# A change to a kernel

A Trainium2 kernel in raw Bass. Each change is traced through the code before it is run; then its result is given, and at the end why.

## The inputs

From the reference program:

~~~python
D_MODEL = 1024
BATCH = 1
SEQ = 1024
DEPTH = 1
CHUNK = 64
S5_WIDTH = 512
S5_GROUP = 16
S5_GROUPS = S5_WIDTH // S5_GROUP
S5_STATE = 64
CONV_WIDTH = 512
CONV_K = 3
ATTN_HEADS = 8
HEAD_DIM = 64
ATTN_WIDTH = ATTN_HEADS * HEAD_DIM
Q_BLOCK = 128
N_BRANCH = 3
MIX_WIDTH = S5_WIDTH + CONV_WIDTH + ATTN_WIDTH
D_FF = 4 * D_MODEL
IN_WIDTH = S5_WIDTH + 3 * CONV_WIDTH + 3 * ATTN_WIDTH + ATTN_HEADS + N_BRANCH * D_MODEL
EPS = 1e-6
NEG_INF = -1e30
N_HEADS = 4
MIX_W = N_HEADS * HEAD_DIM
N_BRANCH_2 = 4
ATT_LEFT_CHUNKS = 8
ATT_BAND = (ATT_LEFT_CHUNKS + 1) * CHUNK
REL_MAX = 256
REL_SIZE = REL_MAX + CHUNK
NEG_BIG = -1e30
HG_BLOCK = 16
LOG_FLOOR = 1e-30
GM_BLOCK = 128
GM_GROUPS = N_HEADS
GM_GROUP_W = MIX_W // GM_GROUPS
CONV_W = 4
LRU_C = 8.0
FFN_HIDDEN = ((8 * D_MODEL // 3 + 255) // 256) * 256
IN_SIZES = [MIX_W] * 11 + [N_BRANCH_2 * D_MODEL]
IN_COLS = sum(IN_SIZES)
_first_inputs = second_inputs
_narrow_inputs = second_inputs
def setup_inputs(seed=0):
    out = dict(first_inputs(seed))
    for name, value in second_inputs(seed + 1).items():
        if name != "x":
            out[name + "_2"] = value
    return out
def setup_inputs(seed=0):
    import zlib
    import numpy as np
    out = dict(_drawn_inputs(seed))
    spreads = {}
    factors = {'b_gate': 8.0,
     's5_a_re': 8.0,
     's5_b_re': 3.307,
     's5_b_im': 3.329,
     's5_c_re': 3.293,
     's5_c_im': 3.295}
    for name, (base, spread) in spreads.items():
        noise = np.random.default_rng([zlib.crc32(name.encode()), seed]).standard_normal(out[name].shape)
        drawn = base * np.exp(spread * noise) if base else spread * noise
        out[name] = __import__('jax').numpy.asarray(drawn.astype(out[name].dtype))
    for name, factor in factors.items():
        out[name] = (out[name] * factor).astype(out[name].dtype)
    return out
~~~

## The kernel

This version passes the check below. Parts that the changes do not touch are left out, as marked.

~~~python
import math
from contextlib import ExitStack, contextmanager
import numpy as np
import concourse.bass as bass
from concourse import mybir
from concourse.alu_op_type import AluOpType as ALU
P = 128
L = 1024
D = 1024
KT = D // P
HALF = 512
HD = 64
# ... lines 13 to 46 left out
class Lane:
    def __init__(self, engine, sem, start):
# ... lines 49 to 51 left out
        self.unit = 1
        COUNTERS.append(self)
        engine.sem_inc(sem, start)
    def after(self, *marks):
        for m in marks:
            if m is not None:
                self.engine.wait_ge(m[0], m[1])
        return self.engine
    def then(self, *marks):
        return self.after((self.sem, self.n), *marks)
    def mark(self, instruction):
        instruction.then_inc(self.sem, self.unit)
        self.n = self.n + self.unit
        self.here += self.unit
        return (self.sem, self.n)
    def last(self):
        return (self.sem, self.n)
    def turn_ago(self, mark):
        return (self.sem, mark[1] - self.per)
class Count(Lane):
    def __init__(self, sem, unit=16):
        self.sem, self.unit = sem, unit
        COUNTERS.append(self)
        self.n = self.here = self.per = 0
@contextmanager
def loop(nc, turns, per):
    start = {c: c.n for c in per}
    fixed = {c: c.n for c in COUNTERS if c not in per}
    with nc.Fori(0, turns) as i:
        for c in per:
            c.n, c.here, c.per = start[c] + i * per[c], 0, per[c]
        yield i
        assert all(c.here == per[c] for c in per), [(c.sem.name, c.here) for c in per]
        assert all(c.n is fixed[c] for c in fixed), [c.sem.name for c in fixed if c.n is not fixed[c]]
    for c in per:
        c.n, c.per = start[c] + turns * per[c], 0
def build(nc, t, out):
    COUNTERS.clear()
    with ExitStack() as ctx:
        _build(nc, ctx, t, out)
def _build(nc, ctx, t, out):
    def sb(at, name, shape, dt=F32, line=LINE):
        fill = -(-(-nc.sbuf_base // 32) * 32) % line // 4
        if 4 * math.prod(shape[1:]) >= line and fill:
            at.enter_context(nc.sbuf_tensor(name + "_fill", [P, fill], F32))
        return at.enter_context(nc.sbuf_tensor(name, shape, dt))
    def twins(at, name, shape):
        with ExitStack() as first:
            plain = sb(first, name, shape)
        return plain, sb(at, name + "_r", shape, F32R)
    def sem(name):
        return ctx.enter_context(nc.semaphore(name))
    def scratch(name, shape):
        return nc.dram_tensor(name, shape, F32, kind="Internal").ap()
    proj1, proj2 = scratch("proj1", (N1, P, L)), scratch("proj2", (N2, P, L))
    mixed1 = scratch("mixed1", (12, P, L))
    mixed2 = scratch("mixed2", (8, P, L))
    x0, x1, x2, x3 = (scratch(n, (KT, P, L)) for n in ("x0", "x1", "x2", "x3"))
    hidden1, hidden2 = scratch("hidden1", (FF1 // P, P, L)), scratch("hidden2", (HID2 // P, P, L))
    sums1, sums2 = scratch("sums1", (FF1 // P // 2, P, 2, L)), scratch("sums2", (HID2 // P // 2, P, 2, L))
    fox_cum = scratch("fox_cum", (FOX_HEADS, L))
    fox_log = scratch("fox_log", (P, L * FOX_HEADS // P))
    s5_u = scratch("s5_u", (4 * P, T, CH))
    V = Lane(nc.vector, sem("vector"), 1024)
    A = Lane(nc.scalar, sem("scalar"), 1024)
    G = Lane(nc.gpsimd, sem("gpsimd"), 1024)
    PE = Lane(nc.tensor, sem("tensor"), 1024)
    load = Count(sem("load"))
    store = Count(sem("store"))
    loads = [Count(sem(f"load{n}")) for n in range(2)]
    stores = [Count(sem(f"store{n}")) for n in range(2)]
    outs = [Count(sem(f"out{n}")) for n in range(2)]
    x_in_sem = [Count(sem(f"x_in{n}")) for n in range(KT)]
    u_in = [Count(sem(f"u_in{n}")) for n in range(4)]
    s5_in = Count(sem("s5_in"))
    dl_in = Count(sem("dl_in"))
    lru_in = Count(sem("lru_in"))
    hg_in = [Count(sem(f"hg_in{n}")) for n in range(2)]
    glu_in = [Count(sem(f"glu_in{n}")) for n in range(2)]
    qk_in = Count(sem("qk_in"))
    v_in = Count(sem("v_in"))
    x0_out = Count(sem("x0_out"))
    bias_load = [Count(sem(f"bias{n}")) for n in range(2)]
    hid_out = [Count(sem(f"hid_out{n}")) for n in range(4)]
    hid_sum = Count(sem("hid_sum"))
    hid_in = [[Count(sem(f"hid_in{m}{n}")) for n in range(KT)] for m in range(2)]
    SP = nc.sync
    background = []
    class Woven:
        def __init__(self, tiles, n_tiles, points):
# ... lines 142 to 148 stand in the diff
        def point(self, n):
            self.passed += n
            self.upto(self.base + int((self.aim - self.base) * min(self.passed, self.points) / self.points))
        def again(self, points, kept=0):
            self.base, self.passed, self.points, self.aim = self.done, 0, points, self.n_tiles - kept
        def beside(self, us):
            self.ahead += us / TILE_US
            whole = int(self.ahead)
            self.ahead -= whole
            self.upto(self.done + whole)
        def whole(self):
# ... lines 160 to 166 stand in the diff
        def evicted(self, evict, *block):
            if self.holds:
# ... lines 169 to 179 stand in the diff
                for _ in self.tiles:
                    raise AssertionError("tiles left over")
            background.pop()
    def blocks_settled(hold):
        for b in background:
            b.settle()
            b.holds = hold
    def point(n=1):
        for b in background:
            b.point(n)
    def barrier():
        marks = [x.last() for x in (V, A, G, PE, load, store, *loads, *stores)]
        if not background:
            marks += [x.last() for x in (*pair_read, *outs)] + [(s_mm, used["units"] + 2)]
        for e in (nc.vector, nc.scalar, nc.gpsimd, nc.sync):
            for s, n in marks:
                e.wait_ge(s, n)
    vec = sb(ctx, "vec", [P, NVEC], line=32)
    tok = sb(ctx, "tok", [P, 2 * L // P])
    ident = sb(ctx, "ident", [P, P])
    causal = sb(ctx, "causal", [P, P])
    ones = sb(ctx, "ones", [P, P])
    raw = sb(ctx, "w_raw", [P, 2, KT * P])
    whi = sb(ctx, "w_hi", [P, 2, KT * P], F32R)
    wlo = sb(ctx, "w_lo", [P, 2, KT * P], F32R)
    pair = [ctx.enter_context(nc.psum_tensor(f"pair{i}", [P, L], F32)) for i in range(2)]
    wide = ctx.enter_context(nc.psum_tensor("wide", [P, L], F32))
    bank = [ctx.enter_context(nc.psum_tensor(f"bank{i}", [P, HALF], F32)) for i in (6, 7)]
    act_hi = sb(ctx, "act_hi", [P, KT, L], F32R)
    act_lo = sb(ctx, "act_lo", [P, KT, L], F32R)
    rs, rs_r = twins(ctx, "rs", [P, L])
    def col(name, i):
        at = VEC[name][0]
        return vec[:, at + i:at + i + 1]
    vec_ready = load.mark(SP.dma_start(vec[:], t["vec"]))
    G.mark(G.then().memset(ident[:], 0.0))
    G.mark(G.then().affine_select(out=ident[:], in_=ident[:], compare_op=ALU.not_equal, fill=1.0, base=0,
                                  pattern=[[-1, P]], channel_multiplier=1))
    G.mark(G.then().memset(causal[:], 0.0))
    G.mark(G.then().affine_select(out=causal[:], in_=causal[:], compare_op=ALU.is_ge, fill=-1e30, base=0,
                                  pattern=[[-1, P]], channel_multiplier=1))
    ones_ready = G.mark(G.then().memset(ones[:], 1.0))
    s_raw = [sem("raw0"), sem("raw1")]
    s_whi = sem("whi")
    s_split = sem("split")
    s_mm = sem("mm")
    for s, e in ((s_whi, nc.scalar), (s_split, nc.gpsimd), (s_mm, nc.tensor)):
        e.sem_inc(s, 2)
    used = {"units": 0, "blocks": 0}
    def split_unit(b, slot, fills, pieces=1):
# ... lines 230 to 241 stand in the diff
        SP.dma_start(raw[:, slot, :], t["stream"][b]).then_inc(s_raw[slot], 16)
    for n in range(2):
        fetch_unit(n, n)
    def first_split():
        split_unit(0, 0, 1)
        fetch_unit(2, 0)
    def products(i, base, per_turn, n_out, tiles, rhs, evict, ahead=False, own=None):
        packed = n_out * tiles == 8 * per_turn
        for o in range(n_out):
            at = (used["blocks"] + o) % 2
            reads, out_pair = pair_read[at], pair[at]
            for k in range(tiles):
                n = o * tiles + k if packed else 8 * o + k
                w, slot = n % 8, (base + n // 8) % 2
                b = i * per_turn + (base + n // 8)
                if w == 0:
                    if not ahead and (own is None or n // 8 + 1 < own):
                        split_unit(b + 1, 1 - slot, i * (per_turn // 2) + ((base + n // 8 + 1) // 2 + 1))
                    if own is None or n // 8 + 1 < own:
                        fetch_unit(b + 3, 1 - slot)
                    nc.tensor.wait_ge(s_split, b + 3)
                if k == 0:
                    nc.tensor.wait_ge(reads.sem, reads.n)
                hi, lo = rhs(o, k)
                w_hi, w_lo = (x[:, slot, w * P:(w + 1) * P] for x in (whi, wlo))
                for n_pass, (wt, a) in enumerate(((w_hi, hi), (w_hi, lo), (w_lo, hi))):
                    for h in range(2):
                        last = nc.tensor.matmul(out_pair[:, h * HALF:(h + 1) * HALF], wt, a[:, h * HALF:(h + 1) * HALF],
                                                start=k == 0 and n_pass == 0, stop=k == tiles - 1 and n_pass == 2)
                if w == 7 or (not packed and k == tiles - 1):
                    last.then_inc(s_mm, 1)
                    ready = (s_mm, b + 3)
                elif k == tiles - 1:
                    ready = PE.mark(last)
                if ahead and (w == 7 or (not packed and k == tiles - 1)):
                    split_unit(b + 2, slot, i * (per_turn // 2) + ((base + n // 8 + 2) // 2 + 1))
                yield
            if background and own is None:
                background[-1].evicted(evict, i, o, out_pair, ready, reads.mark)
            else:
                evict(i, o, out_pair, ready, reads.mark)
    def stage(turns, per_turn, n_out, tiles, rhs, evict, per=None, ahead=False):
        if ahead:
            b = used["units"] + 1
            split_unit(b, b % 2, b // 2 + 1)
        if turns == 1:
            for _ in products(0, used["units"], per_turn, n_out, tiles, rhs, evict):
                pass
        else:
            assert per_turn % 2 == 0 and n_out % 2 == 0
            per = dict(per or {})
            per.update({c: n_out // 2 for c in pair_read})
            with loop(nc, turns, per) as i:
                for _ in products(i, used["units"], per_turn, n_out, tiles, rhs, evict, ahead):
                    pass
        advance(turns * per_turn, turns * n_out)
    def advance(units, blocks):
        used["units"] += units
        used["blocks"] += blocks
    pair_read = [Count(sem(f"pair_read{n}"), 1) for n in range(2)]
    for c in pair_read:
        nc.vector.sem_inc(c.sem, 1)
        c.n = 1
    def act_rhs(o, k):
        return act_hi[:, k, :], act_lo[:, k, :]
    def split_act(src, hi, lo, mark):
        a = A.mark(A.after(mark).copy(hi, src))
        return V.mark(V.after(a).tensor_tensor(lo, src, hi.bitcast(F32), ALU.subtract))
    def row_sums(sq, k, tiles, mark):
        PE.after(mark)
        for h in range(2):
            last = nc.tensor.matmul(wide[:, h * HALF:(h + 1) * HALF], ones[:], sq[:, h * HALF:(h + 1) * HALF],
                                    start=k == 0, stop=k == tiles - 1)
        return PE.mark(last)
    def token_sums(sq, mark, groups):
        g = groups.shape[-1]
        PE.after(mark)
        for j in range(L // P):
            last = nc.tensor.matmul(wide[:, j * g:(j + 1) * g], sq[:, j * P:(j + 1) * P], groups, start=True, stop=True)
        return PE.mark(last)
    def spread_inv_sqrt(rstd, scale, mark, g=1, rows=False, between=None):
# ... lines 323 to 345 left out
    class TwoBlocks:
        def __init__(self, tiles, rhs, split=False, final=False, called=False, home=None):
# ... lines 348 to 353 left out
        def tile(self, o, h, k):
            b = self.base + o
            slot, half = b % 2, slice(h * HALF, (h + 1) * HALF)
            reads, out = pair_read[self.pairs[o]], pair[self.pairs[o]][:, half]
            if not self.begun:
                self.begun = True
                if not self.split and not self.called:
                    split_unit(b + 1, 1 - slot, (b + 1) // 2 + 1, 4 if b else 1)
                if not self.final:
                    fetch_unit(b + 3, 1 - slot)
            if k == 0 and h == 0:
                nc.tensor.wait_ge(s_split, b + 3)
                nc.tensor.wait_ge(reads.sem, reads.n)
            hi, lo = self.rhs(o, k)
            w_hi, w_lo = (x[:, slot, k * P:(k + 1) * P] for x in (whi, wlo))
# ... lines 369 to 381 left out
        def split_home(self, o):
            b = self.base + o
            slot = b % 2
            hi, lo = self.home[:, 2 * o, :], self.home[:, 2 * o + 1, :]
            nc.scalar.wait_ge(s_raw[slot], 16 * (b // 2 + 1))
            nc.scalar.copy(hi, raw[:, slot, :]).then_inc(s_whi, 1)
            nc.gpsimd.wait_ge(s_whi, b + 3)
            nc.gpsimd.tensor_tensor(lo, raw[:, slot, :], hi.bitcast(F32), ALU.subtract).then_inc(s_split, 1)
            if o == 0:
                fetch_unit(b + 2, slot)
# ... lines 392 to 405 left out
    def half_root(n, ps, scale, mark, rows=None):
# ... lines 407 to 445 left out
        added, split, done = {}, {}, {0: [], 1: []}
# ... lines 447 to 526 left out
    def to_dram(dst, row, buf, n=2):
        def evict(i, o, psum, ready, read):
            slot = o % 2
            stored = outs[slot].last()
            done = read(V.after(ready, stored).tensor_tensor(buf[:, slot, :], psum[:], rs[:], ALU.mult))
            SP.wait_ge(*done)
            outs[slot].mark(SP.dma_start(dst[i * n + (row + o)], buf[:, slot, :]))
# ... lines 534 to 546 left out
        done = free
# ... lines 548 to 795 left out
    def s5(first_two, first_evicts, w, stored):
        RE, IM = 0, 1
        with ExitStack() as keep:
# ... lines 799 to 889 left out
            with ExitStack() as at:
# ... lines 891 to 904 left out
                for k in range(KT):
                    g = col("g_pre_mix", k)
                    a = A.mark(A.after(arrived[k]).activation(act_hi[:, k, :], x[:, k, :], ACT.Copy, scale=g))
                    split = V.mark(V.after(a).scalar_tensor_tensor(act_lo[:, k, :], x[:, k, :], g,
# ... lines 909 to 1224 left out
    def hgrn(constants, stored):
# ... lines 1226 to 1228 left out
        with ExitStack() as at:
# ... lines 1230 to 1268 left out
            def decays(i, ln):
                q, vi, g, kf, b = sets[i]
                V.mark(V.then(ln).tensor_tensor(f[:], f[:], b[:], ALU.add))
                for w in background:
# ... lines 1273 to 1489 left out
        for mark in freed:
# ... lines 1491 to 1653 left out
        stage(3, 2, 2, KT, rhs, evict, per={A: 2, G: 2}, ahead=True)
        last_square = []
        bridge(TwoBlocks(KT, act_rhs, split=True), tail_evict, y, squares, lambda k: late.hl[:, k, :].bitcast(F32), x_ready,
               late.square_row, gain, out_dram, next_gain, TwoBlocks(KT, act_rhs, called=True, home=late.hh), head_evict, last_square)
# ... lines 1658 to 1676 left out
    def mlp(late, x_dram, gain, out_dram, next_gain, act_gain, hidden, sums, groups, gated, head_evict=None):
# ... lines 1678 to 1735 left out
        w_free, sums_of, high_of, weights, done = {}, {}, {}, {}, {}
# ... lines 1737 to 1740 left out
        def ring(q, p):
            w = tiles_of(q) * P
            if p > 2:
                slot, at = (first + (p > 4)) % 2, (p - 3) % 2 * HALF
                return whi[:, slot, at:at + w], wlo[:, slot, at:at + w]
# ... lines 1746 to 1771 left out
        def quarters(q):
            u, w = first + 2 * q, tiles_of(q) * P
            r0, r1 = raw[:, u % 2, :], raw[:, (u + 1) % 2, :]
# ... lines 1775 to 1813 left out
        def weights_at(q, p):
# ... lines 1815 to 1829 left out
            elif p == 5:
# ... lines 1831 to 1835 left out
                nc.gpsimd.sem_inc(s_split, 2)
                nc.scalar.sem_inc(s_whi, 2)
# ... lines 1838 to 1880 left out
        nc.gpsimd.sem_inc(s_split, 2)
        nc.scalar.sem_inc(s_whi, 2)
# ... lines 1883 to 2075 left out
        def split_role(g, n, mark=None):
# ... lines 2077 to 2084 left out
        after = used["units"] + 2 * total
# ... lines 2086 to 2178 left out
    with ExitStack() as at:
# ... lines 2180 to 2192 left out
        def evict_u(n, slot, psum, ready, read):
            v = read(V.after(ready, outs[slot].last()).tensor_tensor(
                buf[:, slot, :].rearrange("p (j m) -> p j m", j=T), psum[:].rearrange("p (m j) -> p j m", j=T),
                rs[:].rearrange("p (m j) -> p j m", j=T), ALU.mult))
            SP.wait_ge(*v)
            outs[slot].mark(SP.dma_start(s5_u.rearrange("(n p) j m -> n p (j m)", p=P)[n], buf[:, slot, :]))
# ... lines 2199 to 2365 left out
~~~

## The check

Each version is built for the chip and then run in the instruction-level simulator with its race detector on. The run must end, and the outputs must be finite and agree with the reference within bounds. A version can fail by a data race, a semaphore race, a deadlock, NaN or inf, wrong values, a read of memory that it has not written, or a refusal by the build. The simulator fills memory that was never written with NaN and refuses most reads of bytes that still belong to an earlier tile.

## Change 1, to the kernel above

~~~diff
--- before.py
+++ after.py
@@ -142,7 +142,7 @@
             self.tiles, self.n_tiles, self.points = tiles, n_tiles, points
             self.done = self.passed = 0
             self.base, self.ahead, self.aim = 0, 0.0, n_tiles
-            self.holds, self.held, self.held_at = False, None, 0
+            self.holds, self.held, self.held_at, self.held_low = False, None, 0, None
         def __enter__(self):
             background.append(self)
             return self
@@ -160,7 +160,7 @@
             self.upto(self.done + (1 - self.done) % KT)
         def upto(self, n):
             while self.done < min(n, self.n_tiles):
-                if self.held and self.done == self.held_at + KT - 1:
+                if (self.held or self.held_low) and self.done == self.held_at + KT - 1:
                     self.settle()
                 next(self.tiles)
                 self.done += 1
@@ -169,11 +169,22 @@
                 self.held, self.held_at = (evict, *block), self.done
             else:
                 evict(*block)
+        def lowered(self, low, *unit):
+            if self.holds:
+                self.held_low = (low, *unit)
+                if not self.held:
+                    self.held_at = self.done
+            else:
+                low(*unit)
         def settle(self):
             if self.held:
                 evict, *block = self.held
                 self.held = None
                 evict(*block)
+            if self.held_low:
+                low, *unit = self.held_low
+                self.held_low = None
+                low(*unit)
         def __exit__(self, *failed):
             if not failed[0]:
                 self.upto(self.n_tiles)
@@ -230,12 +241,19 @@
         nc.scalar.wait_ge(s_raw[slot], 16 * fills)
         nc.scalar.wait_ge(s_mm, b + 1)
         nc.scalar.copy(whi[:, slot, :], raw[:, slot, :]).then_inc(s_whi, 1)
+        if pieces == 1 and background:
+            background[-1].lowered(low_unit, b, slot)
+            return
         nc.gpsimd.wait_ge(s_whi, b + 3)
         n = KT * P // pieces
         for at in range(0, KT * P, n):
             last = nc.gpsimd.tensor_tensor(wlo[:, slot, at:at + n], raw[:, slot, at:at + n],
                                            whi[:, slot, at:at + n].bitcast(F32), ALU.subtract)
         last.then_inc(s_split, 1)
+    def low_unit(b, slot):
+        nc.vector.wait_ge(s_whi, b + 3)
+        nc.vector.tensor_tensor(wlo[:, slot, :], raw[:, slot, :], whi[:, slot, :].bitcast(F32),
+                                ALU.subtract).then_inc(s_split, 1)
     def fetch_unit(b, slot):
         if not (isinstance(b, int) and b < 2):
             SP.wait_ge(s_split, b + 1)
~~~

### Trace

**Step 1, the diff in order.**
- `Woven.__init__`: adds `held_low`, initially None.
- `upto`: also settles on `held_low`, when `done == held_at + KT - 1`.
- `lowered`: new; stores `(low, b, slot)` while `holds` is set, and sets `held_at` only if no eviction is held. Otherwise it calls at once.
- `settle`: issues the held eviction, then the held low split.
- `split_unit`: with `pieces == 1` and a non-empty `background`, the residual for `wlo[:, slot, :]` leaves GpSimd and goes to `low_unit`. The ScalarE copy to `whi` and its `s_whi` increment stay.
- `low_unit`: VectorE waits `s_whi >= b + 3`, reads `raw` and `whi`, writes `wlo`, and increments `s_split` by 1.

**Step 2, legality of the new operation.** `tensor_tensor` on VectorE takes two SBUF inputs of [128, 1024] float32, `raw` and `whi.bitcast(F32)`, with an F32R output. `Operands.split_of` already writes an F32R low part from VectorE in the same form. All operands start at partition 0, so the two inputs share a start quadrant. No PSUM is involved and no buffer is added. Nothing here is refused.

**Step 3, bytes of `wlo`, `whi` and `raw` inside one weave.** Take unit 5 in slot 1. ScalarE waits `s_raw`, then `s_mm >= 6`. The counter starts at 2 and unit 3 brings it to 6, so the old user of slot 1 has finished. Then `whi` is written and `s_whi` becomes 8. VectorE waits `s_whi >= 8`, writes `wlo`, and `s_split` becomes 8. The tensor queue waits `s_split >= b + 3`, which is 8. The refill is `fetch_unit(7, 1)`, and it waits `s_split >= 8`. The waits cover all three buffers as long as the eighth count really is unit 5's.

**Step 4, when the held split is issued.** Tile w = 0 of unit b runs at `done = n` and holds unit b+1. If nothing else is held, `held_at = n`, and the settle comes at `done = n + 7`, before tile 7. The first tile of b+1 is at n+8, after the settle. If an eviction was held at n-1, `held_at` stays n-1 and the settle comes at n+6. An eviction held at tile 7 sets `held_at` anew, but by then the low split has gone. Neither call overwrites an unsettled entry. `__exit__` must still settle its last one; its middle lines stay as they were, and the last tile of each unit passes the settle test anyway.

**Step 5, can the hold block a queue?** At w = 0, `fetch_unit(b + 3, 1 - slot)` puts SP behind `s_split >= b + 4`, the count of unit b+1. Before, the GpSimd operation was already issued. Now the VectorE operation may be issued up to seven tiles later. A VectorE instruction issued in that gap that waits for a DMA placed on SP after the fetch would close a cycle: VectorE waits for SP, and SP waits for the low split behind it in VectorE's queue. The evictions themselves do not do this: `V.after(ready, stored)` names a store from an earlier block, issued on SP before this fetch. Whether `hgrn` loads within a held stretch, and where `blocks_settled(True)` stands, is left out. The cycle stays possible but is not shown.

**Step 6, who increments `s_split`.** Previously every printed increment was on GpSimd: `e.sem_inc(s, 2)`, the tail of `split_unit`, `split_home`, and the `sem_inc(s_split, 2)` in `mlp`. One queue gave the residuals' counts in unit order. Now VectorE gives them for weave units, while GpSimd still gives those outside a weave, those that `TwoBlocks` splits with `pieces` 4 and those of `split_home`. Is the count of unit b still ordered before that of b+1 where the engine changes?

**Step 7, entry to a weave by hand.** Let unit b be split by GpSimd before the weave starts, as the first tile of `products` requires: it waits `s_split >= b + 3` and itself splits only b+1. That tile puts unit b+1 on VectorE. The waits are:
- GpSimd, unit b: `s_whi >= b + 3`, then +1.
- ScalarE, unit b+1: `s_raw`, and `s_mm >= b + 2`, met by the matmuls of unit b-1.
- VectorE, unit b+1: `s_whi >= b + 4`, then +1.

None of these waits for GpSimd's low split of b. `s_raw` does not either: `fetch_unit(b + 1)` waits `s_split >= b + 2`, the count of unit b-1. With b = 4, `s_split` stands at 6. If GpSimd is behind with unit 4, VectorE's unit 5 raises it to 7. The tensor queue's `s_split >= 7` then passes while `wlo` slot 0 is unfinished. SP's `fetch_unit(6, 0)`, also waiting for 7, may overwrite `raw` slot 0 while GpSimd reads it.

**Step 8, leaving a weave.** In reverse, VectorE holds unit b and GpSimd takes b+1. GpSimd waits only `s_whi >= b + 4`, and ScalarE's wait is again for unit b-1. VectorE has long evictions in its queue, so GpSimd can get there first.

**Step 9, does something else order the two engines?** `barrier()` waits on marks of V and G. A later V mark follows the low split in VectorE's FIFO queue, but `low_unit` has no mark of its own. GpSimd's residual in `split_unit` also only increments `s_split`, so a G mark covers it only if a later G operation is awaited. The code around each entry and exit is mostly left out, so a cover at every change of engine cannot be excluded. No line of the split protocol supplies one.

**Step 10, weighing.** Buffers and operands close. The riskiest point is the shared counter `s_split`: a single value can be reached by an increment from VectorE or from GpSimd, and the printed waits do not order them. That would be met at the first change of engine, ahead of the possible SP/VectorE cycle in the held stretch. The forecast is a semaphore race, with a hang next and a pass possible if hidden marks happen to order every transition.

Verdict before the run: it fails with a semaphore race (chance of passing: 32 in 100).

### Result

The version failed with a semaphore race.

~~~text
SemaphoreRace: DVE (I-484) increments semaphore 160:split from 5 to 6 and is not ordered after SP (I-422)'s wait for it >= 5, which can be met by Pool (I-420) (incremented it to 5) and also by this update: on hardware the wait may pass after either.
~~~

## Trying a fix

Steps 6 and 7 found this fault. SP's `fetch_unit(4, 0)` waits `s_split >= 5`, unit 2's count by Pool (I-420); the DVE update (I-484) from 5 to 6 is unit 3's in `low_unit`, with no wait on unit 2. Each increment must follow its predecessor, including at the return to GpSimd in `split_unit` and `split_home`.

~~~diff
--- before.py
+++ after.py
@@ -246,4 +246,5 @@
             return
         nc.gpsimd.wait_ge(s_whi, b + 3)
+        nc.gpsimd.wait_ge(s_split, b + 2)
         n = KT * P // pieces
         for at in range(0, KT * P, n):
@@ -253,4 +254,5 @@
     def low_unit(b, slot):
         nc.vector.wait_ge(s_whi, b + 3)
+        nc.vector.wait_ge(s_split, b + 2)
         nc.vector.tensor_tensor(wlo[:, slot, :], raw[:, slot, :], whi[:, slot, :].bitcast(F32),
                                 ALU.subtract).then_inc(s_split, 1)
@@ -405,4 +407,5 @@
             nc.scalar.copy(hi, raw[:, slot, :]).then_inc(s_whi, 1)
             nc.gpsimd.wait_ge(s_whi, b + 3)
+            nc.gpsimd.wait_ge(s_split, b + 2)
             nc.gpsimd.tensor_tensor(lo, raw[:, slot, :], hi.bitcast(F32), ALU.subtract).then_inc(s_split, 1)
             if o == 0:
~~~

Unit b starts at count b + 2 and ends at b + 3, so waiting for b + 2 orders every new increment after those that earlier waits counted, across both changes of engine. The waits add no count and no space. The remaining risks are step 5's cycle between SP's early fetch and the held VectorE split, and a left-out place in `mlp` whose hand-made increments do not follow unit order. A pass is somewhat more likely than not. Chance of passing: 60 in 100.

The patched version failed with a data race.

~~~text
RaceCondition: Single-core race (core 0)
READ(hg_reset) without proper synchronization with prior op WRITE(hg_reset) which is Pool instruction #247, but this READ is only synchronized with Pool instructions through #225.
Prior Instruction I-18320 :  PL Memset wait:S[gpsimd]>=1227 out=[dt.float32@hg_reset_set:[[1024, 128], [1, 1024]]] mode=Const constant=1065353216  update:S[gpsimd]++1
Current Instruction I-19056 : DVE TensorScalarPtr wait:S[vector]>=2444 out=[dt.float32@hg_b0_set:[[1024, 128], [1, 1024]]] in=[dt.float32@hg_reset_set:[[1024, 128], [1, 1024]], 0, dt.float32@hg_f_set:[[1024, 128], [1, 1024]]] op0=AluOpType.mult reverse0=False op1=AluOpType.add reverse1=False apply_transpose=False is_tensor_scalar_addr=False is_scalar_tensor_tensor=True is_tensor_tensor_scan=True negate_second_output=False  update:S[vector]++1
~~~

### A second try, on top of the first

The run shows the first fault gone: no semaphore race is reported, and a data race that it hid now shows. Pool's memset I-18320 (Pool #247) writes `hg_reset`; DVE's scan I-19056 reads it, ordered after Pool only through #225. The left-out code likely leaned on the old chain: Pool's earlier work, its residual's `s_split`, the matmuls, then `ready` into VectorE's eviction. `background[-1].lowered(low_unit, b, slot)` cut it, because Pool no longer takes part. The same early `return` cuts the chain into Pool, its wait for `s_whi`. A repair has to supply both chains at the old place: `low_unit` must wait for Pool's mark taken in `split_unit`, and Pool must keep its `s_whi` wait. One wait at the scan would not mend a reader that comes ahead of it.

~~~diff
--- before.py
+++ after.py
@@ -242,8 +242,8 @@
         nc.scalar.wait_ge(s_mm, b + 1)
         nc.scalar.copy(whi[:, slot, :], raw[:, slot, :]).then_inc(s_whi, 1)
+        nc.gpsimd.wait_ge(s_whi, b + 3)
         if pieces == 1 and background:
-            background[-1].lowered(low_unit, b, slot)
+            background[-1].lowered(low_unit, b, slot, G.last())
             return
-        nc.gpsimd.wait_ge(s_whi, b + 3)
         nc.gpsimd.wait_ge(s_split, b + 2)
         n = KT * P // pieces
@@ -252,5 +252,6 @@
                                            whi[:, slot, at:at + n].bitcast(F32), ALU.subtract)
         last.then_inc(s_split, 1)
-    def low_unit(b, slot):
+    def low_unit(b, slot, pool_done):
+        V.after(pool_done)
         nc.vector.wait_ge(s_whi, b + 3)
         nc.vector.wait_ge(s_split, b + 2)
~~~

The mark taken at `split_unit` covers the marked Pool work that the old residual followed, and `s_split` carries it on to TensorE, SP and later VectorE work. Taking it there, not at the held issue, adds no wait for Pool work issued in the gap. Step 5's cycle through SP remains, as does any cover that rested on an unmarked Pool instruction. Since both chains are restored as a whole, a pass is more likely than another race. Chance of passing: 71 in 100.

The patched version passed the check.

The pass confirms that the counts and the `hg_reset` read are ordered; the patched version was not run on a chip. It cures both faults with more order than the messages ask for: VectorE waits for all of Pool's work marked before the call of `split_unit`, and Pool keeps its `s_whi` wait. Try 1's "Each increment must follow its predecessor" is too strict: following each wait that did not count it would also do. Try 2's "A repair has to supply both chains" is too strict as well: the second message asks only for order from Pool's memset to VectorE's scan, and no message asks for the `s_whi` wait on Pool. Try 2's chain is a guess at left-out lines; no hunk was tested alone.

## Why change 1 failed

Two rules decide the case. An increment that a `wait_ge` did not count, and by which that wait could also be met, must be ordered after that wait or after the increments that it counted. Before the change, Pool's queue gave this for the residuals' increments of `split`, since every one of them came from Pool in unit order.

The second rule is that waiting for a compute instruction's increment also orders the waiter after the earlier compute instructions in that engine's queue. Moving the increment to another engine takes that order away from every reader that had it from nowhere else, even where the count is right. Try 1 ordered the counts but left VectorE's scan without order after Pool's memset of `hg_reset`. That the old increment carried this order is inferred, since the lines around the scan are left out.

A chip could be harmed. The Trainium skill's architecture page says that engines run in parallel and are ordered only by semaphores, so the DMA could overwrite `raw` slot 0 while Pool reads it. The tensor queue's wait for unit 2 could pass early too. No run showed wrong data.

The trace in hindsight. Step 7 decided it. Its example used units 4 and 5; the run met the same pattern one slot pair earlier.

Step 4 is false in "If an eviction was held at n-1, `held_at` stays n-1 and the settle comes at n+6". In `products` the eviction follows the `yield`, so it runs in the same `next` as the new unit's w = 0 tile, at `done = n`. The settle comes at n+7, still before the next unit. The step's "An eviction held at tile 7" is false for the same reason: the eviction is handed over only when the generator resumes after that tile.

Step 5's possible SP/VectorE cycle rested on left-out lines. The patched version keeps the deferral and ran to the end, so no hang showed there. Step 9's doubt about a hidden order is settled for the reported pair by the first message.

Steps 3, 9 and 10 looked only at the split's own buffers and counter. The trace did not ask which other data had been ordered by Pool's place in the chain, and the second run failed on that.

To carry over. When a change moves some of a counting semaphore's increments to another engine, check at every handover, in both directions, that the new engine's increment is ordered after each wait that does not count it, or after the increments which that wait counts. Waiting for the old engine's last increment is one way. Otherwise a wait on a bare value can be met by the wrong unit. Then check which other reads and writes were ordered only because the old engine gave the increment.
